# A change to a kernel

A Trainium2 kernel in Tile. Each change is traced through the code before it is run; then its result is given, and at the end why.

## The inputs

From the reference program:

~~~python
D_MODEL = 1024
BATCH = 1
SEQ = 256
DEPTH = 2
DEC_BATCH = 8
DEC_SEQ = 8
PAST_LEN = 2048
PAGE_SIZE = 128
D_MIX = D_MODEL
RG_WIDTH = D_MIX // 2
RG_BLOCKS = 8
RG_BLOCK = RG_WIDTH // RG_BLOCKS
RG_C = 8.0
DN_HEADS = 4
DN_HEAD_DIM = (D_MIX - RG_WIDTH) // DN_HEADS
DN_WIDTH = DN_HEADS * DN_HEAD_DIM
CONV_WIDTH = 4
CONV_CH = RG_WIDTH + 3 * DN_WIDTH
CHUNK = 64
D_FF = 2816
EPS = 1e-6
IN_COLS = 2 * RG_WIDTH + 4 * DN_WIDTH + 2 * DN_HEADS
kernel_name = 'hymba_rglru_gdn_macaron_step'
_drawn_inputs = setup_inputs
def setup_inputs(seed: int = 0) -> dict:
    key = jax.random.key(seed)
    ks = iter(jax.random.split(key, 40))
    def nrm(shape, scale):
        return jax.random.normal(next(ks), shape, jnp.float32) * scale
    def gain(shape):
        return 1.0 + nrm(shape, 0.05)
    a0 = jax.random.uniform(next(ks), (DEPTH, RG_WIDTH), jnp.float32, 0.9, 0.999)
    p = a0 ** (1.0 / RG_C)
    rg_lambda = jnp.log(p) - jnp.log1p(-p)
    dn_a_log = jnp.log(jax.random.uniform(next(ks), (DEPTH, DN_HEADS), jnp.float32, 1.0, 16.0))
    dt = jnp.exp(jax.random.uniform(next(ks), (DEPTH, DN_HEADS), jnp.float32, np.log(1e-3), np.log(1e-1)))
    dn_dt_bias = jnp.log(jnp.expm1(dt))
    return {
        'x_prompt': nrm((BATCH, SEQ, D_MODEL), 1.0),
        'x_sample': nrm((DEC_BATCH, DEC_SEQ, D_MODEL), 1.0),
        'state_conv': nrm((DEPTH, DEC_BATCH, CONV_WIDTH - 1, CONV_CH), 1.0),
        'state_rglru': nrm((DEPTH, DEC_BATCH, RG_WIDTH), 0.5),
        'state_delta': nrm((DEPTH, DEC_BATCH, DN_HEADS, DN_HEAD_DIM, DN_HEAD_DIM), 0.1),
        'ffn1_norm_pre': gain((DEPTH, D_MODEL)),
        'ffn1_w_up': nrm((DEPTH, D_MODEL, 2 * D_FF), D_MODEL ** -0.5),
        'ffn1_w_down': nrm((DEPTH, D_FF, D_MODEL), D_FF ** -0.5),
        'ffn1_norm_post': gain((DEPTH, D_MODEL)),
        'mix_norm_pre': gain((DEPTH, D_MODEL)),
        'w_in': nrm((DEPTH, D_MODEL, IN_COLS), D_MODEL ** -0.5),
        'conv_w': nrm((DEPTH, CONV_WIDTH, CONV_CH), CONV_WIDTH ** -0.5),
        'conv_b_rg': nrm((DEPTH, RG_WIDTH), 0.02),
        'rg_w_a': nrm((DEPTH, RG_BLOCKS, RG_BLOCK, RG_BLOCK), RG_BLOCK ** -0.5),
        'rg_b_a': nrm((DEPTH, RG_WIDTH), 0.02),
        'rg_w_x': nrm((DEPTH, RG_BLOCKS, RG_BLOCK, RG_BLOCK), RG_BLOCK ** -0.5),
        'rg_b_x': nrm((DEPTH, RG_WIDTH), 0.02),
        'rg_lambda': rg_lambda,
        'dn_a_log': dn_a_log,
        'dn_dt_bias': dn_dt_bias,
        'dn_norm_w': gain((DEPTH, DN_HEAD_DIM)),
        'w_out': nrm((DEPTH, D_MIX, D_MODEL), D_MIX ** -0.5),
        'mix_norm_post': gain((DEPTH, D_MODEL)),
        'ffn2_norm_pre': gain((DEPTH, D_MODEL)),
        'ffn2_w_up': nrm((DEPTH, D_MODEL, 2 * D_FF), D_MODEL ** -0.5),
        'ffn2_w_down': nrm((DEPTH, D_FF, D_MODEL), D_FF ** -0.5),
        'ffn2_norm_post': gain((DEPTH, D_MODEL)),
        'final_norm': gain((D_MODEL,)),
    }
def setup_inputs(seed=0):
    import zlib
    import numpy as np
    out = dict(_drawn_inputs(seed))
    spreads = {}
    factors = {'rg_b_a': 8.0, 'rg_b_x': 7.15}
    for name, (base, spread) in spreads.items():
        noise = np.random.default_rng([zlib.crc32(name.encode()), seed]).standard_normal(out[name].shape)
        drawn = base * np.exp(spread * noise) if base else spread * noise
        out[name] = __import__('jax').numpy.asarray(drawn.astype(out[name].dtype))
    for name, factor in factors.items():
        out[name] = (out[name] * factor).astype(out[name].dtype)
    return out
~~~

## The kernel

This version passes the check below. Parts that the changes do not touch are left out, as marked.

~~~python
from contextlib import ExitStack
import concourse.bass as bass
import concourse.tile as tile
from concourse import mybir
from concourse._compat import with_exitstack
from concourse.masks import make_identity
F32 = mybir.dt.float32
F32R = mybir.dt.float32r
I32 = mybir.dt.int32
AF = mybir.ActivationFunctionType
OP = mybir.AluOpType
PSUM = bass.MemoryType.PSUM
D = 1024
KD = 8
# ... lines 15 to 17 left out
T = NP + NB * SL
# ... lines 19 to 33 left out
MP = 5
# ... lines 35 to 47 left out
WD = 10
WE = 20
XE = 4
PW = [1]
WT = [3, 3, 3, 7, 7]
# ... lines 53 to 59 stand in the diff
    return ap.to_broadcast([ap.shape[0], n])
def il(ap):
    return ap.rearrange("p (a b) -> p b a", a=2)
def pr(ap):
    return ap.rearrange("p (b a) -> p b a", a=2)
@with_exitstack
def trunk(ctx, tc, x_prompt, x_sample, state_conv, state_rglru, state_delta,
          ffn1_norm_pre, ffn1_w_up, ffn1_w_down, ffn1_norm_post,
          mix_norm_pre, w_in, conv_w, conv_b_rg, rg_w_a, rg_b_a, rg_w_x, rg_b_x,
# ... lines 69 to 75 left out
    consts = ctx.enter_context(tc.tile_pool(name="consts", bufs=1))
    wts = ctx.enter_context(tc.tile_pool(name="wts", bufs=3))
    aux = ctx.enter_context(tc.tile_pool(name="aux", bufs=2))
    mmp = ctx.enter_context(tc.tile_pool(name="mmp", bufs=3, space=PSUM))
    smp = ctx.enter_context(tc.tile_pool(name="smp", bufs=4, space=PSUM))
    stp = ctx.enter_context(tc.tile_pool(name="stp", bufs=1, space=PSUM))
    tmp = ctx.enter_context(tc.tile_pool(name="tmp", bufs=2))
    HF = [slice(0, 64), slice(64, 128)]
    TOK = ((0, 128), (128, 256), (192, 320))
    C = {}
    rows = {}
    def mmtile():
        return mmp.tile([128, 512], F32, name="mm")
    def smtile():
        return smp.tile([128, 512], F32, name="sm")
    cnt = [0]
    def ptile():
        cnt[0] += 1
        return mmtile() if cnt[0] % 7 < 3 else smtile()
    def sttile():
        return stp.tile([128, 512], F32, name="st")
    def wload(src, r0, nk, c0, spare=False, sub=None, tok=None):
        raw = wts.tile([128, 8, 128], F32, name="raw", bufs=5)
        nc.sync.dma_start(raw[:, :nk], src[r0:r0 + nk * 128, c0:c0 + 128].rearrange("(k p) c -> p k c", p=128))
        if spare:
            w = aux.tile([128, 16, 128], F32R, name="aux")
            wh, wl = w[:, 0:8], w[:, 8:16]
        else:
            wh = wts.tile([128, 8, 128], F32R, name="wh")
            wl = wts.tile([128, 8, 128], F32R, name="wl")
        with tc.high_priority(offset=HPW):
            act(wh[:, :nk], raw[:, :nk], *((AF.Copy,) if tok is None or tok[0] else (AF.Identity, tok[1]())))
            if tok is not None and tok[0]:
                with tc.high_priority(offset=HPX):
                    stt(wl, raw, tok[1](), wh.bitcast(F32), op0=OP.add, op1=OP.subtract)
                return wh, wl
            (sub or dve).tensor_sub(wl[:, :nk], raw[:, :nk], wh[:, :nk].bitcast(F32))
        return wh, wl
    class Blk:
        def __init__(self, alloc, rows=128):
            self.alloc, self.rows, self.t = alloc, rows, None
        def ps(self):
            if self.t is None:
                self.t = self.alloc()
            return self.t[0:self.rows, 0:T]
    class Unit:
        def __init__(self, load, blk, xs, nk=8, k0=0, first=True, last=True, done=None, order=None):
            self.load, self.blk, self.xs, self.nk, self.k0 = load, blk, xs, nk, k0
            self.first, self.last, self.done, self.w, self.pos = first, last, done, None, 0
            self.seq = [(k, q) for k in order or range(nk) for q in range(3)]
        def mm(self):
            k, p = self.seq[self.pos]
            w = self.w[p == 1][:, k, :]
            xx = self.xs(p == 2, self.k0 + k)
            self.pos += 1
            pe.matmul(self.blk.ps(), w, il(xx), start=self.first and self.pos == 1,
                      stop=self.last and self.pos == 3 * self.nk)
    class Fill:
        def __init__(self, units, spare=()):
            self.u, self.i, self.spare = units, 0, spare
        def prefetch(self, upto):
            for i, u in enumerate(self.u[:upto]):
                if u.w is None:
                    u.w = u.load(i in self.spare)
        def __call__(self, n):
            while n > 0 and self.i < len(self.u):
                u = self.u[self.i]
                self.prefetch(self.i + 3)
                u.mm()
                n -= 1
                if u.pos == 3 * u.nk:
                    self.i += 1
                    if u.done:
                        u.done(u.blk.t)
        def to(self, i):
            while self.i < min(i, len(self.u)):
                self(1)
        def inter(self, n, steps):
            us = self.u[self.i:self.i + n]
            self.prefetch(self.i + n)
            for _ in range(steps):
                for u in us:
                    u.mm()
                    u.mm()
                for u in us:
                    u.mm()
        def warm(self, n):
            u = self.u[0]
            for _ in range(n):
                pe.matmul(u.blk.ps(), u.w[0][:, 0, :], il(u.xs(False, 7)), start=True, stop=True)
        def inter_done(self, n, start=0):
            for u in self.u[start:n]:
                if u.done:
                    u.done(u.blk.t)
    ident = consts.tile([128, 128], F32, name="ident")
# ... lines 171 to 177 left out
    rsb2 = consts.tile([128, T], F32, name="rsb2")
    def xsplit(lo, k):
        return (xl if lo else xh)[:, k, :]
    def sqrt_table():
        act(tmp.tile([128, 1], F32, name="r2"), acc[:, 0:1], AF.Sqrt)
    def sqtile():
        return tmp.tile([128, T], F32, name="sq", bufs=3)
# ... lines 185 to 192 left out
    def rstd(ps, eps=None):
# ... lines 194 to 211 left out
    def softplus(out, y, shape, scale_t):
        n = [0]
        def t():
            n[0] += 1
            return tmp.tile([128, 16], F32, name=f"sp{n[0]}")[:, 0:shape]
        ay, e, z, z2, p = t(), t(), t(), t(), t()
        stt(ay, y, -1.0, y, op0=OP.mult, op1=OP.max)
        act(e, ay, AF.Exp, scale=-1.0)
# ... lines 220 to 223 left out
        dve.tensor_scalar(p, z2, 1.0 / 17, None, op0=OP.mult)
        for c in (15, 13, 11, 9, 7, 5, 3):
            stt(p, p, 1.0 / c, z2, op0=OP.add, op1=OP.mult)
        stt(p, p, 1.0, z, op0=OP.add, op1=OP.mult)
        dve.tensor_scalar(ay, y, 0.0, None, op0=OP.max)
        stt(p, p, 2.0, ay, op0=OP.mult, op1=OP.add)
# ... lines 230 to 232 left out
    def vcol(nm, i):
        return C["vec"][:, 0, rows[nm] + i:rows[nm] + i + 1]
    def build_consts(sg):
# ... lines 236 to 238 left out
        for nm, v in (("f1pre", ffn1_norm_pre), ("f1post", ffn1_norm_post), ("mpre", mix_norm_pre),
                      ("mpost", mix_norm_post), ("f2pre", ffn2_norm_pre), ("f2post", ffn2_norm_post)):
            nc.sync.dma_start(vr[nr:nr + 16, 0], v.rearrange("l (k p) -> (l k) p", p=128))
            rows[nm] = nr
            nr += 16
        for nm, v in (("cb", conv_b_rg), ("ba", rg_b_a), ("bx", rg_b_x), ("lam", rg_lambda)):
            nc.sync.dma_start(vr[nr:nr + 8, 0], v.rearrange("l (k p) -> (l k) p", p=128))
            rows[nm] = nr
# ... lines 247 to 251 left out
        dve.tensor_scalar(one, rsb2[:, :128], 0.0, 1.0, op0=OP.min, op1=OP.max)
        U = C["U"] = consts.tile([128, 128], F32, name="U")
        pool.affine_select(out=U, in_=one, pattern=[[1, 128]], compare_op=OP.is_ge, fill=0.0, base=0,
                           channel_multiplier=-1)
        mnP = C["mnP"] = consts.tile([128, 128], F32, name="mnP")
        dve.tensor_scalar(mnP, U, 1.0, 1e30, op0=OP.subtract, op1=OP.mult)
        Lt = sg.tile([128, 128], F32, name="Lt")
        dve.tensor_scalar(Lt, U, -1.0, 1.0, op0=OP.mult, op1=OP.add)
        Us = sg.tile([128, 128], F32, name="Us")
        dve.tensor_sub(Us, U, ident)
        same8 = C["same8"] = consts.tile([128, 128], F32, name="same8")
        Bp = ident
        for s in LEV:
# ... lines 265 to 267 left out
            else:
                B = sg.tile([128, 128], F32, name="B", bufs=3)
# ... lines 270 to 272 left out
            pool.affine_select(out=Bv, in_=on, pattern=[[-s2, nq], [0, s2]], compare_op=OP.is_ge, fill=0.0,
                               base=0, channel_multiplier=1)
            pool.affine_select(out=Bv, in_=Bv, pattern=[[s2, nq], [0, s2]], compare_op=OP.is_ge, fill=0.0,
                               base=s2 - 1, channel_multiplier=-1)
            d = sg.tile([128, 128], F32, name="Bd", bufs=2)
            dve.tensor_sub(d, B, Bp)
            if s == 1:
                mN[s] = consts.tile([128, 64], I32, name=f"mN{s}")
            else:
                mT[s] = consts.tile([128, 64], I32, name=f"mT{s}")
# ... lines 283 to 288 left out
        U8 = C["U8"] = consts.tile([128, 128], F32, name="U8")
        dve.tensor_mul(U8, U, same8)
        mn8 = C["mn8"] = consts.tile([128, 64], F32, name="mn8")
        identc = C["identc"] = consts.tile([128, 64], F32, name="identc")
        sel4 = C["sel4"] = consts.tile([128, 4], F32, name="sel4")
# ... lines 294 to 299 stand in the diff
            dve.tensor_copy(identc[r], ident[r, r])
            dve.tensor_scalar(mn8[r], U8[r, r], 1.0, 1e30, op0=OP.subtract, op1=OP.mult)
        nal = C["nal"] = consts.tile([128, 2, NU], F32, name="nal")
        dtb = C["dtb"] = consts.tile([128, 2, NU], F32, name="dtb")
        sm0 = sg.tile([128, 2, 2, 4], F32, name="sm0")
        for i, v in enumerate((dn_a_log, dn_dt_bias)):
# ... lines 306 to 308 left out
            for t in range(2):
                dve.tensor_scalar(dst[:, :, 4 * t:4 * t + 4], sm0[:, i], one[:, 0:1], None, op0=OP.mult)
            for h, r in enumerate(HF):
                dve.tensor_scalar(dst[r, :, 8:10], sm0[r, i].rearrange("p l (q h) -> p l q h", h=2)[:, :, :, h],
                                  one[r, 0:1], None, op0=OP.mult)
        act(nal, nal, AF.Exp)
        dve.tensor_scalar(nal, nal, -1.0, None, op0=OP.mult)
        mhalf = C["mhalf"] = consts.tile([128, NU], F32, name="mhalf")
        dve.memset(mhalf, -0.5)
        def late():
            vec = C["vec"] = consts.tile([128, 3, 128], F32, name="vec")
            vps = ptile()
            for i in range(3):
                pe.transpose(vps[:, i * 128:(i + 1) * 128], vr[:, i], ident)
            act(vec.rearrange("p a b -> p (a b)"), vps[:, 0:384], AF.Copy)
            half_post = C["half_post"] = consts.tile([128, 4, 8], F32, name="half_post")
            for i, nm in enumerate(("f1post", "f2post")):
                act(half_post[:, 2 * i:2 * i + 2],
                    vec[:, 0, rows[nm]:rows[nm] + 16].rearrange("p (l k) -> p l k", l=2), AF.Copy, scale=0.5)
            hcw = C["hcw"] = consts.tile([128, 128], F32, name="hcw")
            dve.tensor_scalar(hcw, vec[:, 1], 0.5, None, op0=OP.mult)
            if ZM:
                dve.tensor_scalar(vec[:, 2, 64:66], vec[:, 2, 64:66], 0.5, None, op0=OP.mult)
            a, b = rows["ba"], rows["bx"] + 8
            dve.tensor_scalar(vec[:, 0, a:b], vec[:, 0, a:b], 0.5, None, op0=OP.mult)
            nsp8 = C["nsp8"] = consts.tile([128, 8], F32, name="nsp8")
            sp8 = C["sp8"] = consts.tile([128, 8], F32, name="sp8")
            ln_ = sg.tile([128, 8], F32, name="ln_")
            dve.tensor_scalar(ln_, vec[:, 0, rows["lam"]:rows["lam"] + 8], -1.0, None, op0=OP.mult)
            m8 = sg.tile([128, 8], F32, name="m8")
            dve.memset(m8, -4.0)
# ... lines 340 to 346 stand in the diff
            side[0]()
        F.warm(4)
        sumsq_mm(st, slast, False, True)
        if side[1]:
            side[1]()
        with tc.high_priority(offset=HPB):
            rs = rstd(st)
        rb = rowbc(rs)
        if side[2]:
            side[2]()
        F.warm(12)
        st2 = sttile()
        for k in range(KD):
            t = tmp.tile([128, T], F32, name="bt")
            with tc.high_priority(offset=HPB):
                dve.tensor_mul(t, hp[:, k], rb[:, :T])
                dve.tensor_add(x[:, k], x[:, k], t)
                split_x(k, vcol(gname, 8 * l + k))
            s = sqtile()
# ... lines 366 to 371 stand in the diff
        with tc.high_priority(offset=HPB):
            rs = rstd(st2)
        F(10)
        rb2 = rowbc(rs)
        act(rsb2, rb2[:, :T], AF.Copy)
    def xtoken():
        z = tmp.tile([128, 1], F32, name="tk", bufs=6)
        dve.tensor_scalar(z, x[:, WX, 0:1], 0.0, 0.0, op0=OP.max, op1=OP.min)
        return z
    def outblock(m, ps, col, nat=True):
# ... lines 382 to 388 left out
        act(h_, v, AF.Copy, scale=col)
        accum(m, KD, s)
        return s
    class Ffn:
        def __init__(self, l, w_up, w_down, postcol, last=False, pre=FP):
# ... lines 394 to 396 left out
            self.fp = self.ex.enter_context(tc.tile_pool(name="ffn", bufs=2))
            self.gh = self.fp.tile([128, KF, T], F32R, name="gh", bufs=1)
            self.gl = self.fp.tile([128, KF, T], F32R, name="gl", bufs=1)
            def gsplit(lo, k):
                return (self.gl if lo else self.gh)[:, k, :]
            units = []
            self.pg = {}
            self.slast = None
            for j in range(KF):
                for c in range(2):
                    units.append(Unit(lambda a, j=j, c=c: wload(w_up[l], 0, 8, c * DFF + j * 128, a,
                                                                          *self.st0(2 * j + c)), Blk(ptile), xsplit,
                                      done=lambda ps, j=j, c=c: self.up_done(j, c, ps)))
            for m in range(KD):
                b = Blk(ptile)
                for u0, nk in ((0, 8), (8, 8), (16, 6)):
                    units.append(Unit(lambda a, m=m, u0=u0, nk=nk: wload(w_down[l], u0 * 128, nk, m * 128), b,
                                      gsplit, nk=nk, k0=u0, first=u0 == 0, last=u0 == 16,
                                      done=(lambda ps, m=m: self.down_done(m, ps)) if u0 == 16 else None))
            self.F = Fill(units, (2, 3) if pre > 2 else (SN, SN + 1))
            self.n = 4
            self.F.prefetch(pre)
        def st0(self, i):
            if self.pre:
                return (dve, (False, xtoken)) if i == 4 else ()
            if i >= len(WT):
                return ()
            def tok():
                z = tmp.tile([128, 1], F32, name="tk", bufs=6)
# ... lines 426 to 428 left out
            return (pool if i in PW else dve), (i == 0, tok)
        def up_done(self, j, c, ps):
# ... lines 431 to 435 left out
            dve.tensor_mul(t1, self.pg[j][:, :T], rsb2)
            act(t1, t1, AF.Silu)
            dve.tensor_mul(t2, ps[:, :T], rsb2)
            dve.tensor_mul(t2, t2, t1)
            h = il(self.gh[:, j])
            act(h, pr(t2), AF.Copy)
            dve.tensor_sub(il(self.gl[:, j]), pr(t2), h.bitcast(F32))
# ... lines 443 to 447 left out
        def run(self, mids=()):
# ... lines 449 to 457 left out
            st = sttile()
# ... lines 459 to 462 left out
        def run_last(self):
# ... lines 464 to 470 left out
            hT = (fin.tile([128, 2, D], F32, name="hT", bufs=1), fin.tile([128, 1, D], F32, name="hT2", bufs=1))
            for m in range(KD):
                F.to(2 * KF + 3 * m)
# ... lines 474 to 477 left out
                if m == KD - 1:
                    st = sttile()
                    sumsq_mm(st, acc, True, False)
                    sqrt_table()
            F.to(len(F.u))
            sumsq_mm(st, self.slast, False, True)
            self.xpose(self.hm, hT, KD - 1)
            rs = rstd(st)
            ss = tmp.tile([128, 3], F32, name="rs")
# ... lines 487 to 492 left out
            for t in range(3):
                stt(xT[t], hT[t], rs[:, t:t + 1], xT[t], op0=OP.mult, op1=OP.add)
# ... lines 495 to 497 left out
                act(r2s[t], ss[:, t:t + 1], AF.Sqrt, scale=1.0 / D, bias=eps_t)
            for t in (0, 1, 2):
                dve.reciprocal(r2s[t], r2s[t])
                if t == 1:
                    act(xT[t], yg, AF.Copy, scale=r2s[t])
                else:
                    stt(xT[t], xT[t], r2s[t], gfb, op0=OP.mult, op1=OP.mult)
# ... lines 505 to 509 left out
        def xpose(self, src, dst, m):
            ps = ptile()
            for t, (a, b) in enumerate(TOK):
                pe.transpose(ps[:, t * 128:(t + 1) * 128], src[:, a:b], ident)
            for i, (a, b) in enumerate(((0, 256), (256, 384))):
                act(dst[i][:, :, m * 128:(m + 1) * 128], ps[:, a:b].rearrange("p (t c) -> p t c", c=128), AF.Copy)
        def tail_block(self, m, ps):
            s = sqtile()
            act(s, ps[:, :T], AF.Square)
            self.hm = tmp.tile([128, T], F32, name="bt")
            act(self.hm, ps[:, :T], AF.Copy, scale=self.postcol(m))
            accum(m, KD, s)
            self.slast = s
    def rowtile():
        return consts.tile([27, 512], F32, name="row", bufs=2)
    def state_prep(l):
        stT = consts.tile([128, 16, 24], F32, name="stT")
# ... lines 527 to 531 left out
        def xp(qs):
            for q in qs:
                sp = smtile()
                for c in range(4):
                    pe.transpose(sp[:, c * 24:(c + 1) * 24], rows_[q][:, c * 128:(c + 1) * 128], ident[0:24, 0:24])
                act(stT[:, 4 * q:4 * q + 4].rearrange("p a b -> p (a b)"), sp[:, 0:96], AF.Copy)
        def first():
            xp((2, 1))
            load((3, 0))
        return lambda: load((2, 1)), stT, first, lambda: xp((3, 0))
    class Mixer:
        def __init__(self, l, side):
            self.l, self.stT, self.late_state = l, side[1], side[3]
# ... lines 545 to 567 stand in the diff
                for h in range(2):
                    nc.gpsimd.dma_start(wbd[64 * h:64 * h + 64, i, :, 64 * h:64 * h + 64],
                                        v[l].rearrange("(c h) i j -> h i c j", h=2)[h])
            self.nct = consts.tile([128, 16, 27], F32, name="nct")
            self.rgl = consts.tile([128, 4, 9], F32, name="rgl")
# ... lines 573 to 578 left out
        def mt(self, shape, name, bufs=1, dt=F32):
            return self.mp.tile(shape, dt, name=name, bufs=bufs)
# ... lines 581 to 584 left out
        def conv(self, ct, ps, outp, outs):
            l, mt, vec, nct = self.l, self.mt, C["vec"], self.nct
            tanh = ct >= 4 and (0, 2, 1, 3)[ct // 4] <= TK
            def cwc(w):
                i = (l * 4 + w) * 16 + ct
                return C["hcw"][:, i:i + 1] if tanh else vec[:, 1, i:i + 1]
# ... lines 591 to 594 left out
            dve.tensor_mul(cb[:, 3:3 + NP], ps[:, 0:NP], rsb2[:, 0:NP])
            dve.tensor_mul(cs[:, :, 3:11], ps[:, NP:T].rearrange("p (b s) -> p b s", s=SL),
                           rsb2[:, NP:T].rearrange("p (b s) -> p b s", s=SL))
# ... lines 598 to 601 left out
            if ct < 4:
                act(co, cb[:, 0:CVW], AF.Identity, scale=cwc(0), bias=vcol("cb", 4 * l + ct))
            else:
                act(co, cb[:, 0:CVW], AF.Copy, scale=cwc(0))
            for w in range(1, 4):
                stt(co, cb[:, w:w + CVW], cwc(w), co, op0=OP.mult, op1=OP.add)
            cos = cw_[:, NP + 3:PADW].rearrange("p (b w) -> p b w", w=11)[:, :, 0:SL]
            outs = outs.rearrange("p (b s) -> p b s", s=SL)
            if tanh:
# ... lines 611 to 616 left out
                for o, t_, c_ in ((outp, th[:, 0:NP], co[:, 0:NP]), (outs, ths, cos)):
                    if md == 0:
                        stt(o, t_, 1.0, c_, op0=OP.add, op1=OP.mult)
                    elif md == 1:
                        pool.tensor_mul(o, t_, c_)
                    else:
                        pool.tensor_mul(t_, t_, c_)
                        pool.tensor_add(o, t_, c_)
            else:
                f = AF.Copy if ct < 4 else AF.Silu
# ... lines 627 to 636 stand in the diff
            self.conv(4 + h, ps, self.qa[:, h], self.qas[:, h])
        def v_done(self, h, ps):
            self.conv(12 + h, ps, self.va[:, h], self.vas[:, h])
        def rg_done(self, c, ps):
            self.conv(c, ps, self.xr[:, c, 0:NP], self.xr[:, c, NP:T])
        def token(self, a):
            t = self.mt([128, 1], "tok", 2)
            dve.tensor_scalar(t, a, 0.0, 0.0, op0=OP.max, op1=OP.min)
            return t
        def gate_done(self, c, ps):
            assert self.scanned
            t = tmp.tile([128, T], F32, name="bt")
            dve.tensor_mul(t, ps[:, :T], rsb2)
            act(t, t, AF.Gelu_apprx_tanh, bias=self.tok)
            dve.tensor_mul(self.xr[:, c], self.xr[:, c], t)
        def z_done(self, h, ps):
            if h == 0:
                self.zz = self.mt([128, 4, T], "ka")
            dve.tensor_mul(self.zz[:, h], ps[:, :T], rsb2)
        def run(self):
            l, mt, F = self.l, self.mt, self.F
            U, U8, mnP, mn8 = C["U"], C["U8"], C["mnP"], C["mn8"]
            same8, sel4, sel16, identc = C["same8"], C["sel4"], C["sel16"], C["identc"]
            vec, mhalf = C["vec"], C["mhalf"]
            ka, kas, qa, qas, va, vas = self.ka, self.kas, self.qa, self.qas, self.va, self.vas
# ... lines 662 to 673 stand in the diff
            with tc.high_priority(offset=HPO):
                dve.tensor_copy(L[:, :, 0:8].rearrange("p k (t h) -> p t k h", t=2),
                                tp[:, 0:16].rearrange("p (t k h) -> p t k h", t=2, k=2))
                for h, r in enumerate(HF):
                    dve.tensor_copy(L[r, :, 8:10], tp[r, 16:24].rearrange("p (k q h) -> p k q h", k=2, q=2)[:, :, :, h])
                dve.tensor_add(t0_, L[:, 1], C["dtb"][:, l])
                softplus(g, t0_, NU, C["nal"][:, l])
                act(beta, L[:, 0], AF.Exp, scale=-1.0)
# ... lines 682 to 684 left out
            def sumsq_units(c0, src, srcs, hs):
                for h in hs:
# ... lines 687 to 692 left out
                    else:
                        sx = tmp.tile([128, NH, 64], F32, name="sqs")
# ... lines 695 to 698 left out
            F(FL[1])
            self.late_state()
            F(FL[2])
            gp = smtile()
# ... lines 703 to 709 left out
            GE = mt([128, 62], "GE")
            eG, eGL, eSel, eKD = GE[:, 0:10], GE[:, 10:20], GE[:, 20:52], GE[:, 52:62]
# ... lines 712 to 718 left out
            F(FL[3])
            grs = []
            for t in range(2):
                gr = smtile()
                grs.append(gr)
# ... lines 724 to 726 left out
            gr = smtile()
            for p in range(2):
                pe.matmul(gr[:, 128 * p:128 * p + 128], bc(g[:, 8 + p:9 + p], 128), U8, start=True, stop=True)
            with tc.high_priority(offset=HPO):
# ... lines 731 to 742 left out
                dve.tensor_scalar(negEG, eG, -1.0, None, op0=OP.mult)
# ... lines 744 to 752 left out
            def tok(u0, src, srcs, dst, scl, sums=None):
# ... lines 754 to 798 left out
            F(FL[7])
            Tt = mt([128, NU, 64], "Tt")
            Nt = mt([128, NU, 64], "Nt")
            pool.tensor_copy(Nt, identc.unsqueeze(1).to_broadcast([128, NU, 64]))
            def Aq(u, h):
                return nA[HF[h], u, HF[h]] if u < 8 else nAs[HF[h], u - 8]
            def mb(m, n):
                return m.unsqueeze(1).to_broadcast([m.shape[0], n, 64])
            def quads(us, lhs, rhs):
                ps = smtile()
# ... lines 809 to 812 left out
            with tc.high_priority(offset=HPO):
                for t in range(2):
                    for h in range(NH):
                        u = 4 * t + h
                        stt(nA[:, u], kk[t][:, h * 128:h * 128 + 128], negc[:, u:u + 1], Dp[:, u],
                            op0=OP.mult, op1=OP.mult)
# ... lines 819 to 822 left out
                for p in range(2):
                    stt(nAs[:, p], kks[:, 64 * p:64 * p + 64], negc[:, 8 + p:9 + p], Ds[:, p], op0=OP.mult, op1=OP.mult)
                dve.copy_predicated(Nt[:, 8:10], mb(mN[1], 2), nAs)
                dve.transpose(flat(Tt[:, 8:10]), flat(Nt[:, 8:10]))
            def qk(t):
                tk = slice(t * 128, t * 128 + 128)
                ps = smtile()
# ... lines 830 to 832 left out
            def qks():
                ps = smtile()
# ... lines 835 to 839 left out
            def qsum():
                sumsq_units(10, qa, qas, (3, 4))
                dve.tensor_scalar(qss, ssp[:, 10:20], 128.0 * EPS, 128.0 * EPS * EPS, op0=OP.mult, op1=OP.add)
            kz = hp.rearrange("p (h k) t -> p h k t", h=NH)
            kzd = kz.rearrange("p h k (b w) -> p h k b w", w=40)[:, :, :, :, 0:SL]
            kso = mt([128, 2, 2, 128], "kso")
            SS = []
            pool.memset(kz, 0.0)
            def kq_prep():
# ... lines 849 to 853 left out
                for p in range(2):
                    S = aux.tile([128, 2, NB, 128], F32, name="aux")
                    SS.append(S)
# ... lines 857 to 859 left out
            def skq(p, i):
                if i == 0:
                    kqp[p] = smtile()
# ... lines 863 to 865 left out
                        h, c = 2 * p + j // 2, 160 * (j % 2) + 32 * b
                        pe.matmul(ps[32 * j:32 * j + 32, 128 * i:128 * i + 128], kz[:, h, i, c:c + 32],
                                  SS[p][:, j // 2, 4 * (j % 2) + b], start=b == 0, stop=b == 3)
                F(FK[2 * p + i])
                if i:
# ... lines 871 to 878 stand in the diff
                return lambda: skq(p, hh)
            extra = {(2, 1): [kq_prep], (2, 0): [lambda: qk(0)], (4, 1): [lambda: qk(1)], (4, 0): [qks],
                     (8, 1): [qsq(0), kqs(0, 0)], (8, 0): [qsq(1), kqs(0, 1)], (16, 1): [qsq(2), kqs(1, 0)],
                     (16, 0): [kqs(1, 1)], (32, 1): [qsum]}
# ... lines 883 to 889 stand in the diff
                Y = {}
                for a, b in grp:
                    y = quads(range(a, b), Aq, lambda u, h: Tt[HF[h], u])
                    ys = mt([128, 8, 64], "PY", 2) if a == 0 else mt([128, 2, 64], "PYs")
                    with tc.high_priority(offset=HPO):
                        act(ys[:, 0:b - a], y, AF.Copy)
# ... lines 896 to 911 left out
            act(Nf[0:64, :, 0:64], Nt[0:64, 0:8], AF.Copy)
            act(Nf[64:128, :, 64:128], Nt[64:128, 0:8], AF.Copy)
            F(FZ[5])
            ps = smtile()
            for u in range(8):
                pe.matmul(ps[64:128, 64 * u:64 * u + 64], nA[0:64, u, 64:128], Tt[0:64, u], start=True, stop=True)
            ys = mt([128, 8, 64], "PY", 2)
            act(flat(ys[64:128]), ps[64:128], AF.Copy)
            F(FY[5])
            ps = smtile()
# ... lines 922 to 928 stand in the diff
                F(FL[10])
            oss = mt([128, NU], "oss")
            fs = mt([128, NU], "fs")
            por = mt([128, NU * 128], "qa").rearrange("p (u c) -> p u c", c=128)
            ots = {}
            def scale_o(u0, n):
# ... lines 935 to 937 left out
                stt(fs[:, us], oss[:, us], 1.0 / 128, qss[:, us], op0=OP.mult, op1=OP.add)
                pool.tensor_tensor(fs[:, us], fs[:, us], mhalf[:, us], op=OP.pow)
                for i in range(n):
                    if SO:
                        dve.tensor_scalar(por[:, u0 + i], por[:, u0 + i], fs[:, u0 + i:u0 + i + 1], None, op0=OP.mult)
                    else:
                        act(por[:, u0 + i], por[:, u0 + i], AF.Copy, scale=fs[:, u0 + i:u0 + i + 1])
            def bank4(f):
                ps = smtile()
                for h in range(NH):
# ... lines 948 to 954 stand in the diff
                    for i, (dst, bn) in enumerate(((rt, "ba"), (it, "bx"))):
                        ps = smtile()
                        pe.matmul(ps[:, :T], self.wbd[:, i, c], xr[:, c], start=True, stop=True)
                        act(dst[:, c], ps[:, :T], AF.Tanh, scale=0.5, bias=vcol(bn, 4 * l + c))
                        F(FL[12])
                aa = mt([128, 4, T], "vo")
                for c in range(4):
                    i8 = 4 * l + c
                    n4, p4 = C["nsp8"][:, i8:i8 + 1], C["sp8"][:, i8:i8 + 1]
                    act(aa[:, c], rt[:, c], AF.Exp, scale=n4, bias=n4)
                    act(rt[:, c], rt[:, c], AF.Tanh, scale=p4, bias=p4)
                for c in range(4):
                    stt(it[:, c], it[:, c], 1.0, xr[:, c], op0=OP.add, op1=OP.mult)
# ... lines 968 to 972 left out
                    stt(rt[:, c], a2, 1.0, rt[:, c], op0=OP.add, op1=OP.mult)
                for c in range(4):
                    act(rt[:, c], rt[:, c], AF.Sqrt, scale=0.25)
                    dve.tensor_mul(it[:, c], it[:, c], rt[:, c])
                    h0 = vec[:, 2, 32 * l + c:32 * l + 32:4]
# ... lines 978 to 982 left out
                    dve.tensor_tensor_scan(xr[:, c], aa[:, c], it[:, c], 0.0, op0=OP.mult, op1=OP.add)
# ... lines 984 to 988 left out
            for t in range(2):
                u0 = 4 * t
                if t:
                    rg()
                    ps = bank4(lambda d, h: pe.matmul(d, ka[:, h, 128:256], S1[:, h], start=True, stop=True))
                    with tc.high_priority(offset=HPO):
                        for h in range(NH):
                            stt(vn[:, u0 + h], ps[:, h], negEG[:, u0 + h:u0 + h + 1], vn[:, u0 + h],
                                op0=OP.mult, op1=OP.add)
                    F(FL[13])
                ps = bank4(lambda d, h: pe.matmul(d, Nf[:, u0 + h], vn[:, u0 + h], start=True, stop=True))
                with tc.high_priority(offset=HPO):
                    for h in range(NH):
                        act(vn[:, u0 + h], ps[:, h], AF.Copy, scale=dd[:, u0 + h:u0 + h + 1])
                F(FL[14])
                ps = bank4(lambda d, h: pe.matmul(d, kd[:, u0 + h], vn[:, u0 + h], start=True, stop=True))
                F(FL[15])
                po = smtile()
# ... lines 1007 to 1011 left out
                with tc.high_priority(offset=HPO):
                    if t == 0:
                        dve.tensor_copy(S1, ps)
                    else:
                        for h in range(NH):
                            stt(S1[:, h], S1[:, h], eGL[:, u0 + h:u0 + h + 1], ps[:, h], op0=OP.mult, op1=OP.add)
                act(por[:, u0:u0 + 4], po.rearrange("p (u c) -> p u c", c=128), AF.Copy)
                F(FL[16])
                scale_o(u0, 4)
            nc.gpsimd.dma_start(dn_p[l, 0].rearrange("h d e -> d h e"), S1)
            with tc.high_priority(offset=HPO):
                for p in range(2):
                    u = 8 + p
                    stt(vn[:, u], kso[:, 0, p], negEG[:, u:u + 1], vn[:, u], op0=OP.mult, op1=OP.add)
            F(FL[17])
            ps = smtile()
# ... lines 1028 to 1031 left out
            with tc.high_priority(offset=HPO):
                for p in range(2):
                    u = 8 + p
                    act(vn[:, u], ps[:, 128 * p:128 * p + 128], AF.Copy, scale=dd[:, u:u + 1])
            F(FL[18])
            pso = smtile()
# ... lines 1038 to 1040 left out
            dve.tensor_add(por[:, 8:10], pso[:, 0:256].rearrange("p (u c) -> p u c", c=128), kso[:, 1])
            scale_o(8, 2)
            ves = []
            for p in range(2):
                ve = mt([128, 4, 128], ("nA", "at")[p])
# ... lines 1046 to 1052 stand in the diff
                act(gp, hp[:, 7, 0:1], AF.Gelu_apprx_tanh)
                self.tok = tok = self.token(gp)
                for h in range(NH):
                    t = tmp.tile([128, T], F32, name="bt")
                    act(t, zz[:, h], AF.Tanh, scale=0.5, bias=tok)
                    stt(zz[:, h], t, 1.0, zz[:, h], op0=OP.add, op1=OP.mult)
            else:
                tok = self.token(hp[:, 7, 0:1])
                for h in range(NH):
                    act(zz[:, h], zz[:, h], AF.Silu, bias=tok)
                self.tok = self.token(zz[:, 3, 0:1])
            mh = {0: mt([128, 4, T], "vo", 1, F32R), 1: None}
            ml = {}
            for p in range(2):
# ... lines 1067 to 1069 left out
                F(FL[19])
                ps2 = [smtile() for _ in range(4)]
# ... lines 1072 to 1081 left out
            def finish_o(u0, n, c0, cw):
                pt = smtile()
                for i in range(n):
                    pe.transpose(pt[:, i * 128:(i + 1) * 128], por[:, u0 + i], ident)
                v = zz[:, :, c0:c0 + cw]
                dve.tensor_mul(v, pt[:, 0:n * 128].rearrange("p (h i) -> p h i", h=NH), v)
                dnw = vec[:, 2, 64 + l:65 + l]
                act(mh[1][:, :, c0:c0 + cw], v, AF.Copy, scale=dnw)
                stt(ml[1][:, :, c0:c0 + cw], v, dnw, mh[1][:, :, c0:c0 + cw].bitcast(F32), op0=OP.mult, op1=OP.subtract)
            def split_r(c):
                act(mh[0][:, c], xr[:, c], AF.Copy)
                dve.tensor_sub(ml[0][:, c], xr[:, c], mh[0][:, c].bitcast(F32))
            for t in range(2):
                finish_o(4 * t, 4, 128 * t, 128)
                F(FL[21])
# ... lines 1097 to 1113 stand in the diff
            self.slast = outblock(m, ps, vcol("mpost", 8 * self.l + m), False)
        def outputs(self):
            l, rgl, nct = self.l, self.rgl, self.nct
            def rg_out():
                ps = smtile()
                for c in range(4):
                    pe.transpose(ps[0:9, c * 128:(c + 1) * 128], rgl[:, c], ident)
                rgo = rowtile()[0:9]
                act(rgo, ps[0:9], AF.Copy)
                nc.gpsimd.dma_start(rg_p[l], rgo[0:1])
                nc.gpsimd.dma_start(rg_s[l], rgo[1:9])
            def cv(q):
                ps = smtile()
                for c in range(4):
                    pe.transpose(ps[0:27, c * 128:(c + 1) * 128], nct[:, 4 * q + c], ident)
                nco = rowtile()
                act(nco, ps[0:27], AF.Copy)
# ... lines 1131 to 1139 left out
    def ffn1(l, pre=FP):
        return Ffn(l, ffn1_w_up, ffn1_w_down, lambda m: C["half_post"][:, l, m:m + 1], pre=pre)
    def ffn2(l):
        return Ffn(l, ffn2_w_up, ffn2_w_down, lambda m: C["half_post"][:, 2 + l, m:m + 1], last=l == DEPTH - 1)
    ph = ffn1(0, 0)
    vr0 = ph.fp.tile([16, 128], F32, name="vr0", bufs=1)
    nc.scalar.dma_start(vr0, ffn1_norm_pre.rearrange("l (k p) -> (l k) p", p=128))
    xtok = ph.fp.tile([128, 3, D], F32, name="xtok", bufs=1)
# ... lines 1148 to 1150 left out
    make_identity(nc, ident)
    dve.memset(ones, 1.0)
    dve.memset(eps_t, EPS)
    act(tmp.tile([128, 1], F32, name="r2"), eps_t, AF.Sqrt)
    dve.tensor_copy(ph.gh[:, 0], bc(ones[:, 0:1], T))
    gp0 = ph.fp.tile([128, 16], F32, name="gp0", bufs=1)
    F = ph.F
# ... lines 1158 to 1160 left out
        ps = sttile()
# ... lines 1162 to 1164 left out
    ps = mmtile()
    pe.transpose(ps[:, 0:16], vr0, ident[0:16, 0:16])
    act(gp0, ps[:, 0:16], AF.Copy)
    dummies(WE - 9)
    def xin(k):
        ps = smtile()
        for t in range(2):
            pe.transpose(ps[:, t * 128:(t + 1) * 128], xtok[:, t, k * 128:(k + 1) * 128], ident)
        pe.transpose(ps[:, 256:320], xtok[0:64, 2, k * 128:(k + 1) * 128], ident[0:64, 0:64])
        with tc.high_priority(offset=HPX):
            if k in XC:
                act(x[:, k], ps[:, :T], AF.Copy)
            else:
                dve.tensor_copy(x[:, k], ps[:, :T])
        with tc.high_priority(offset=HPS):
            split_x(k, gp0[:, k:k + 1])
    for k in range(XA):
        xin(k)
        for i, w in enumerate(WT):
            if w == k:
                F.prefetch(i + 1)
# ... lines 1186 to 1197 left out
    F.prefetch(5)
    F.inter(n, KD - XB)
    F.i = n
    ss = tmp.tile([128, 3], F32, name="rs")
# ... lines 1202 to 1204 left out
        with tc.high_priority(offset=HPQ):
            act(hpf[0:r, :D], xtok[0:r, t], AF.Square, accum_out=ss[0:r, t:t + 1])
    eps2 = tmp.tile([128, 1], F32, name="r2")
    dve.tensor_scalar(eps2, x[:, XE, 0:1], 0.0, EPS, op0=OP.min, op1=OP.max)
    rs = rstd(ss, eps2)
    rb2 = smtile()
    for t, r in enumerate((128, 128, 64)):
        pe.transpose(rb2[:, t * 128:t * 128 + r], bc(rs[0:r, t:t + 1], 128), ident[0:r, 0:r])
    act(rsb2, rb2[:, :T], AF.Copy)
    late = []
    sgx = ExitStack()
    def consts_a():
        late.append(build_consts(sgx.enter_context(tc.tile_pool(name="stg", bufs=1))))
# ... lines 1218 to 1220 left out
    for l in range(DEPTH):
        side = state_prep(l)
        mids = [(14, side[0])]
        if l == 0:
# ... lines 1225 to 1231 stand in the diff
        if l + 1 < DEPTH:
            nxt_side = None
            st, s = ph.run()
            ph = ffn1(l + 1)
            boundary(st, s, "f1pre", l + 1, ph.F, ph.n, [])
        else:
            ph.run_last()
_INS = ['x_prompt', 'x_sample', 'state_conv', 'state_rglru', 'state_delta',
        'ffn1_norm_pre', 'ffn1_w_up', 'ffn1_w_down', 'ffn1_norm_post',
        'mix_norm_pre', 'w_in', 'conv_w', 'conv_b_rg', 'rg_w_a', 'rg_b_a', 'rg_w_x', 'rg_b_x',
# ... lines 1242 to 1246 left out
def kernel(**inputs):
# ... lines 1248 to 1254 left out
    for name in _INS:
        a = _np.ascontiguousarray(inputs[name])
        arrays[f"in_{name}_dram"] = a
        args.append(nc.dram_tensor(f"in_{name}_dram", a.shape, _mybir.dt.from_np(a.dtype), kind="ExternalInput").ap())
    for i, (shape, dtype) in enumerate(_OUTS):
        dt = _mybir.dt.from_np(_np.dtype(dtype))
        args.append(nc.dram_tensor(f"out_{i}_dram", shape, dt, kind="ExternalOutput").ap())
# ... lines 1262 to 1265 left out
~~~

## The check

Each version is built for the chip and then run in the instruction-level simulator with its race detector on. The run must end, and the outputs must be finite and agree with the reference within bounds. A version can fail by a data race, a semaphore race, a deadlock, NaN or inf, wrong values, a read of memory that it has not written, or a refusal by the build. The simulator fills memory that was never written with NaN and refuses most reads of bytes that still belong to an earlier tile. Tile gives a tile its slot at its first write; tiles of one tag take their slots in the order in which the code first writes them, while other ready work may be reordered; a deadlock over slots is found when the kernel is built. The race detector takes semaphore waits and drains, with what follows from them, as order. Queue order serves between TensorE's matmuls and transposes, except in the row-tile case below; on another engine it does not order a compute instruction's write after an earlier compute instruction's read, whatever the distance. It also counts as data races, when nothing orders them, two engines on one PSUM bank and 32-partition quadrant, reads included; two matmuls from different row tiles of one tiling mode into one bank and quadrant; and two Pool instructions in which different Q7 cores both read or both write the same 16 partitions, the cores being counted from each operand's start partition. A wait on an engine's compute instruction covers its earlier compute instructions. Most reads of SBUF or PSUM bytes last written under another tensor's name are refused, padding included.

## Change 1, to the kernel above

~~~diff
--- before.py
+++ after.py
@@ -53,7 +53,7 @@
 PS = [(0, 1, 2), (0, 2, 1), (0, 2, 1)]
 PO = [0, 0, -1, 0, 1, 1, -1, 2, 2, -1, 2, 1, -1]
 XC = []
-FL = [14, 37, 32, 9, 15, 8, 0, 14, 0, 11, 10, 4, 0, 11, 5, 0, 11, 12, 14, 6, 0, 11, 16]
+FL = [0, 37, 32, 9, 15, 8, 0, 4, 0, 11, 10, 4, 0, 11, 5, 0, 11, 12, 14, 6, 0, 11, 16]
 FZ = [11, 11, 11, 22, 8, 17]
 FY = [10, 10, 5, 3, 11, 6]
 def bc(ap, n):
@@ -294,6 +294,10 @@
         for j in range(4):
             r = slice(32 * j, 32 * j + 32)
             dve.tensor_copy(sel4[r], same8[r, 32 * j:32 * j + 32:8])
+        sel8 = C["sel8"] = consts.tile([128, 8], F32, name="sel8")
+        dve.tensor_add(sel8, ident[:, 0:8], ident[:, 32:40])
+        dve.tensor_add(sel8, sel8, ident[:, 64:72])
+        dve.tensor_add(sel8, sel8, ident[:, 96:104])
         sel16 = C["sel16"] = consts.tile([128, 16], F32, name="sel16")
         dve.tensor_copy(sel16, same8[:, 0:128:8])
         for h, r in enumerate(HF):
@@ -340,7 +344,7 @@
             softplus(nsp8, ln_, 8, m8)
             dve.tensor_scalar(sp8, nsp8, -1.0, None, op0=OP.mult)
         return late
-    def boundary(st, slast, gname, l, F, n, side):
+    def boundary(st, slast, gname, l, F, n, side, hook=None):
         side = list(side) + [None] * 3
         cnt[0] = -1
         if side[0]:
@@ -366,6 +370,8 @@
             act(s, x[:, k], AF.Square)
             accum(k, KD, s, pool if AP else dve)
             F.inter(n, 1)
+            if hook:
+                hook(k)
         F.i = n
         sumsq_mm(st2, acc, True, False)
         sumsq_mm(st2, s, False, True)
@@ -545,23 +551,24 @@
             self.ex = ExitStack()
             self.mp = self.ex.enter_context(tc.tile_pool(name="mix", bufs=1))
             wsr = tmp.tile([128, 8, 8], F32, name="wsr", bufs=1)
-            wsh = tmp.tile([128, 8, 8], F32R, name="wsh", bufs=1)
-            wsl = tmp.tile([128, 8, 8], F32R, name="wsl", bufs=1)
+            ws = self.ws = tmp.tile([128, 11, 8], F32, name="ws", bufs=1)
             nc.sync.dma_start(wsr, w_in[l][:, 3072:3080].rearrange("(k p) c -> p k c", p=128))
-            act(wsh, wsr, AF.Copy)
-            dve.tensor_sub(wsl, wsr, wsh.bitcast(F32))
-            units = [Unit(lambda a: (wsh, wsl), Blk(smtile, 8), xsplit, done=lambda ps: self.scal_done(ps))]
+            pool.memset(ws[:, 8:11], 0.0)
+            g0 = rows["mpre"] + 8 * l
+            dve.tensor_mul(ws[:, 0:8], wsr, C["vec"][:, 0, g0:g0 + 8].unsqueeze(2).to_broadcast([128, 8, 8]))
+            self.scps = None
+            units = []
             for base, fn in ((1024, self.k_done), (512, self.q_done), (1536, self.v_done), (0, self.rg_done),
                              (2560, self.z_done), (2048, self.gate_done)):
                 for h in range(4):
-                    units.append(Unit(lambda a, c=base + 128 * h: wload(w_in[l], 0, 8, c, a, tok=(False, xtoken) if c == 512 else None), Blk(smtile if base + h == 1027 else mmtile), xsplit,
+                    units.append(Unit(lambda a, c=base + 128 * h: wload(w_in[l], 0, 8, c, a, tok=(False, xtoken) if c == 512 else None), Blk(smtile if base + h in (1027, 512) else mmtile), xsplit,
                                       done=lambda ps, h=h, fn=fn: fn(h, ps)))
             for m in range(KD):
                 units.append(Unit(lambda a, m=m: wload(w_out[l], 0, 8, m * 128), Blk(mmtile if m < 3 else ptile),
                                   lambda lo, k: self.msplit(lo, k), order=(4, 5, 6, 7, 0, 1, 2, 3), done=lambda ps, m=m: self.out_done(m, ps)))
-            self.F = Fill(units, (3, 4))
+            self.F = Fill(units, (2, 3))
             self.n = 4
-            self.F.prefetch(MP)
+            self.F.prefetch(4)
             wbd = self.wbd = self.mt([128, 2, 4, 128], "wbd")
             pool.memset(wbd, 0.0)
             for i, v in enumerate((rg_w_a, rg_w_x)):
@@ -627,10 +634,20 @@
                 kw = dict(bias=self.tokq) if self.tokq is not None and ct >= 4 else {}
                 act(outp, co[:, 0:NP], f, **kw)
                 act(outs, cos, f, **kw)
-        def scal_done(self, ps):
-            sc8 = self.sc8 = self.mt([8, 512], "PY", 2)
-            dve.tensor_mul(sc8[:, 0:320], ps[0:8, :T], rsb2[0:8])
-            dve.tensor_mul(sc8[:, 320:384], ps[0:8, 256:320], rsb2[0:8, 256:320])
+        def scal(self, k):
+            if k % 4 < 3:
+                return
+            if k == 3:
+                self.scps = smtile()
+            for j in range(4):
+                i = k - 3 + j
+                w = self.ws.rearrange("p k c -> p (k c)")[:, 8 * i:8 * i + 32]
+                pe.matmul(self.scps[32 * j:32 * j + 32, :T], w, x[:, i], start=k == 3, stop=k == 7)
+        def scal_done(self):
+            ps = self.scps
+            sc8 = self.sc8 = self.mt([128, 512], "PY", 2)
+            dve.tensor_mul(sc8[:, 0:320], ps[:, :T], rsb2)
+            dve.tensor_mul(sc8[:, 320:384], ps[:, 256:320], rsb2[:, 256:320])
         def k_done(self, h, ps):
             self.conv(8 + h, ps, self.ka[:, h], self.kas[:, h])
         def q_done(self, h, ps):
@@ -662,12 +679,12 @@
             xr = self.xr
             def flat(a):
                 return a.rearrange("p u c -> p (u c)")
-            F.inter_done(2)
-            F.inter_done(4, 2)
+            self.scal_done()
+            F.inter_done(4)
             F(FL[0])
             tp = smtile()
             for t in range(3):
-                pe.transpose(tp[:, t * 8:(t + 1) * 8], self.sc8[:, t * 128:(t + 1) * 128], ident[0:8, 0:8])
+                pe.matmul(tp[:, t * 8:(t + 1) * 8], self.sc8[:, t * 128:(t + 1) * 128], C["sel8"], start=True, stop=True)
             sv = mt([128, 12, NU], "sv")
             beta, g, ss, rk, negc, dd, kds, negEG, nk, t0_ = (sv[:, i] for i in range(10))
             L = mt([128, 2, NU], "L")
@@ -871,8 +888,8 @@
                     for b in range(2 * NB):
                         c = 16 * p + b
                         Sb = SS[p][:, b // NB, b % NB]
-                        dve.tensor_scalar(Sb, Sb, eSel[:, c:c + 1], None, op0=OP.mult)
-                    act(kso[:, :, p], ps[:, 0:256].rearrange("p (k c) -> p k c", k=2), AF.Copy)
+                        act(Sb, Sb, AF.Copy, scale=eSel[:, c:c + 1])
+                    dve.tensor_copy(kso[:, :, p], ps[:, 0:256].rearrange("p (k c) -> p k c", k=2))
             def qsq(*hs):
                 return lambda: sumsq_units(10, qa, qas, hs)
             def kqs(p, hh):
@@ -883,7 +900,7 @@
             for li, s in enumerate(LEV[1:]):
                 grp = [(0, 8), (8, 10)] if s < 8 else [(0, 8)]
                 if s == 2:
-                    F.to(9)
+                    F.to(8)
                 F(FZ[li])
                 for f in extra.get((s, 1), ()):
                     f()
@@ -922,7 +939,7 @@
             for u in range(8):
                 pe.matmul(ps[0:64, 64 * u:64 * u + 64], ys[64:128, u], Nt[64:128, u], start=True, stop=True)
             act(Nf[0:64, :, 64:128], ps[0:64].rearrange("p (u c) -> p u c", c=64), AF.Copy)
-            F.to(13)
+            F.to(12)
             F(FL[9])
             for u0 in (0, 4, 8):
                 tok_v(u0)
@@ -948,7 +965,7 @@
                     f(ps[:, h * 128:(h + 1) * 128], h)
                 return ps.rearrange("p (h c) -> p h c", h=NH)
             def rg():
-                F.to(17)
+                F.to(16)
                 F(FL[11])
                 rt, it = hp[:, 4:8], hp[:, 0:4]
                 for c in range(4):
@@ -1046,7 +1063,7 @@
                 pool.tensor_tensor(ve, vn[:, 8 + p].unsqueeze(1).to_broadcast([128, 4, 128]),
                                    sel4.unsqueeze(2).to_broadcast([128, 4, 128]), op=OP.mult)
                 ves.append(ve)
-            F.to(21)
+            F.to(20)
             zz = self.zz
             if ZM:
                 gp = mt([128, 1], "gp")
@@ -1097,17 +1114,17 @@
             finish_o(8, 2, NP, 64)
             ml[0] = mt([128, 4, T], "qa", 1, F32R)
             for c in range(4):
-                F.to(22 + c)
+                F.to(21 + c)
                 split_r(c)
             self.msplit = lambda lo, k: (ml if lo else mh)[k // 4][:, k % 4]
             F.inter(2, 4)
-            F.to(31)
+            F.to(30)
             sqrt_table()
-            F.to(24 + KD)
+            F.to(23 + KD)
             F(FL[22])
             st = sttile()
             sumsq_mm(st, acc, True, False)
-            F.to(25 + KD)
+            F.to(24 + KD)
             self.ex.close()
             return st, self.slast
         def out_done(self, m, ps):
@@ -1225,7 +1242,7 @@
             mids = [(4, consts_a), (10, consts_b)] + mids
         st, s = ph.run(mids)
         mx = Mixer(l, side)
-        boundary(st, s, "mpre", l, mx.F, mx.n, [None, side[2]])
+        boundary(st, s, "mpre", l, mx.F, mx.n, [None, side[2]], mx.scal)
         st, s = mx.run()
         ph = ffn2(l)
         boundary(st, s, "f2pre", l, ph.F, ph.n, mx.outputs())
~~~

### Trace

1. Hunks in order.
- `FL`: entry 0 goes 14→0, entry 7 goes 14→4.
- `sel8`: new [128, 8] tile in `consts`.
- `boundary`: new `hook`, called after `F.inter(n, 1)`.
- `Mixer.__init__`: `wsh`/`wsl` (F32R) become `ws` [128, 11, 8] F32. The scalar unit leaves `units`, unit 512 moves to tag `sm`, the spares become (2, 3), and the prefetch 4.
- `scal`/`scal_done`: column-tiled matmuls into one `sm` tile; `sc8` grows to 128 partitions.
- `run`: `inter_done(4)`, and a matmul by `sel8` replaces three transposes.
- `skq`: scaling moves to ScalarE, the `kso` copy to VectorE.
- All `F.to` indices drop by one; the mixer's boundary passes `mx.scal`.

2. Writes of `ws`. `pool.memset(ws[:, 8:11], 0.0)` fills columns 64..87, and the `tensor_mul` into `ws[:, 0:8]` fills 0..63. Together they cover all 88. The gain is `C["vec"][:, 0, g0:g0 + 8]` with `g0 = rows["mpre"] + 8 * l`, the columns that `vcol("mpre", 8*l+k)` gives `split_x`. Does `C["vec"]` exist when the Mixer is built? `late()` makes it and `half_post` together. The FFN's `postcol` reads `half_post` for the down blocks, inside `ph.run(mids)`, before `Mixer(l, side)`. It exists.

3. `scal` by hand. At k=0..2 it returns. At k=3, i = 0..3, and `8*i:8*i+32` gives 0:32, 8:40, 16:48, 24:56. At k=7, i = 4..7 gives 32:64 through 56:88. All lie inside 88 written columns. The output is `scps[32j:32j+32, :T]`, 32 rows by 320 fp32 = 1280 bytes, one bank. Row 32j+c with c<8 is column c of chunk i; rows c≥8 are weights of chunks i+1..i+3 (or zeros) against `x[:, i]`, finite products.

4. Do the four starts disturb each other? `start=k == 3` is set once per quadrant j. The Trainium skill (PSUM page) says a first matmul clears the bits of its bank only in the 32-partition quadrants written. So j=1 leaves quadrant 0 alone, and the k=7 matmuls add. All contract over 128 rows, hence one row tile with different column tiles; no row-tile conflict arises. `skq` writes the same 32j slices from 32-column stationaries.

5. Is `x[:, i]` final and in the right column order? The hook at k=3 follows `dve.tensor_add(x[:, k], x[:, k], t)` for k=0..3, and k=7 follows 4..7. The units stream `il(xx)`; in `up_done`, `il(gh)` is set to `pr(t2)`, so the streamed order is natural. `x` is natural, as `xin` writes it. The columns match `rsb2`.

6. Selection. `sel8[p, c]` sums ident columns c, 32+c, 64+c, 96+c, so it is 1 where p mod 32 = c. `sc8[:, t*128:(t+1)*128]` transposed times `sel8` sums the four quadrant partials: chunks 0+4, 1+5, 2+6, 3+7, eight in all. `sc8` columns 0:384 are all written, on all 128 rows; junk rows meet an exact 0 and are finite. Each VectorE multiply has one PSUM input. Three `start=True` matmuls into `tp` each complete at once; a later clear removes bits, not data. `tp[:, t*8+c]` keeps the old layout.

7. Slots of tag `sm` (4). Boundary order: the side's two transpose tiles, `rb`, `k3` (unit 3, first written at k=0), `scps` (k=3), then `F(10)`. `F.i = n` is 4, so `F(10)` starts unit 4, which is q0 on `smtile`. Then comes `rb2`. Suspicion: with `rowbc` taking one `sm` tile, are five needed at once? The live ones at `rb2` are k3, scps and q0. The printed reads of `rb` are the loop's `tensor_mul`s, which do not depend on `rb2`, so its slot returns. Four suffice. `rowbc`'s own allocation is left out. Next, `act(rsb2, ...)` frees `rb2`, `scal_done` frees `scps`, and `inter_done(4)` frees k3 before `tp`. No cycle shows.

8. Slots of tag `mm` (3). Units 0..2 hold all three through the boundary. Had q0 stayed on `mm`, `F(10)` would have needed a fourth before `inter_done`; the `(1027, 512)` line avoids that. q1 opens in `F(37)`, after `inter_done(4)`. `F.warm` now uses unit 0, an `mm` tile with 128 rows and loaded weights; its result is overwritten by unit 0's own start.

9. Weight slots. Units 0, 1 take `wh`/`wl` and 2, 3 take `aux`. `F(10)` prefetches 4, 5, 6 into three `wh` slots: one free, two freed by units 0 and 1, whose last matmuls precede. The `aux` tiles are free before `kq_prep`'s `S`, since units 2 and 3 end in the boundary.

10. Fill counts. Before: 10+14 finished k3, then 37+32+9+15+3*8+0+14 = 131 matmuls from q0. Now 10+0+37+32+9+15+3*8+0+4 = 131. Both stand at q0..q3 and v0 done and 11 into v1. In between, q2 ends in `F(FL[2])` and q3 in `F(FL[4])`, both earlier than before. q0 ends in `F(37)`, as before. The q tiles are thus ready no later than needed.

11. Indices. Units were 1+24+8 = 33 and are 32; `F.to(24 + KD)` = 32 ends all. `F.to(8)` is k and q, 12 adds v, 16 rg, 20 z, `21 + c` the gates. `inter_done(4)` calls k0..k3, and `scal_done` is called directly.

12. `skq`. `act(Sb, Sb, AF.Copy, scale=eSel[:, c:c+1])` has a per-partition SBUF scale in ScalarE, legal, and follows the matmuls reading `Sb`; Tile orders that and the VectorE read of the PSUM tile. `kso[:, :, p]` is [128, 2, 128], matching the source.

13. Space. `wsh`+`wsl` took 512 bytes per partition and `ws` takes 352; `sel8` adds 32. `sc8` stays 2048 bytes per partition under tag `PY`. Total use falls.

14. Weighing. No fault was found. The riskiest new access is `scps`, an `sm` tile held with k3 and q0 until `rsb2` exists; `act(rsb2, rb2[:, :T], AF.Copy)` can run in the slot that `rb` gives back, which closes it on the printed lines. The remaining doubt is the hidden body of `rowbc`. The forecast is a pass.

Verdict before the run: it passes the check (chance of passing: 88 in 100).

### Result

The version passed the check. It also gave the right result on a Trainium2 chip.

## Why change 1 passed

A near version deadlocked:

~~~text
DeadlockException: Deadlock detected!
Tile cb_2999 (needed by I-3000, InstMemset from kernel.py::600) is waiting for a slot of tag 'cb' (without tag= or offset=, a tile's tag is its name) of pool 'mix' (bufs=3); all of that tag's slots are held by cb_2957, cb_2971, cb_2985.
Tile mm_2938 (needed by I-2939, InstMatmult from kernel.py::131) is waiting for a slot of tag 'mm' (without tag= or offset=, a tile's tag is its name) of pool 'mmp' (bufs=3); all of that tag's slots are held by mm_2687, mm_2740, mm_2743.
[cut]
~~~

From that version to this one (the hunks that bear on the fault; 3 others are left out):

~~~diff
--- before.py
+++ after.py
@@ -563,5 +562,5 @@
                              (2560, self.z_done), (2048, self.gate_done)):
                 for h in range(4):
-                    units.append(Unit(lambda a, c=base + 128 * h: wload(w_in[l], 0, 8, c, a, tok=(False, xtoken) if c == 512 else None), Blk(smtile if base + h == 1027 else mmtile), xsplit,
+                    units.append(Unit(lambda a, c=base + 128 * h: wload(w_in[l], 0, 8, c, a, tok=(False, xtoken) if c == 512 else None), Blk(smtile if base + h in (1027, 512) else mmtile), xsplit,
                                       done=lambda ps, h=h, fn=fn: fn(h, ps)))
             for m in range(KD):
~~~

The tightest place is tag `mm`, `bufs=3`. With the scalar unit gone, units 0 to 2 (k0, k1, k2) hold all three slots from the first `F.inter(n, 1)` (k0's opens already in `F.warm(4)`) and keep them until `F.inter_done(4)`. `F.i = n` is 4, so the boundary's `F(10)` opens q0 before `rb2`. The line `Blk(smtile if base + h in (1027, 512) else mmtile)` puts q0 on `sm`.

The near version has `base + h == 1027`, so q0 asks for a fourth `mm` slot. Its message shows a matmul's `mm_2938` waiting on `mm_2687`, `mm_2740`, `mm_2743`, likely q0 behind k0 to k2. The k tiles are freed only after `conv` multiplies them by `rsb2`, whose `rb2` comes after `F(10)` in the code; the deadlock suggests that Tile did not move `rb2` ahead of the waiting matmul. `cb_2999` is likely the fourth conv, stuck behind three that cannot finish. The other differing lines (`sel8`, `ws`, the `scal` operands) take no `mm` tile.

Before change 1, unit 4 was k3, already on `smtile`, so `F(10)` opened no fourth `mm` tile.

The rule is from the code (`bufs=3`) and the message.

The trace in hindsight. The forecast was right. Step 8 decided it: it names the fourth `mm` tile and the `(1027, 512)` line, which is what the near version lacks. Recounted: 10+0+37+32+9+15+3*8+0+4 = 131, 96 for four q units, 24 for v0 and 11 into v1; 33 units become 32; `ws` reaches column 88; `ws` 352 + `sel8` 32 against 512 bytes.

Step 7 rests on the left-out `rowbc`, and step 5 on the left-out `split_x`. Step 2 infers when `late()` runs from the reads of `half_post`. The pass settles those doubts for the `sm` slots, the column order and `vec`. Step 14 ranks `scps` above q0's slot, though the near version's failure was on `mm`.

To carry over. When a unit is removed from a software-pipelined list whose PSUM tiles share a small tag, recount which units are open at each fixed-count fill, and whether the next unit opened needs a slot freed only by work issued later.
